# Filler matmuls on the tensor engine while a stage's first units wait for the normalised activations

A Trainium2 kernel in raw Bass, reviewed for correctness before it was run.

## The reference

~~~python
import math
import jax
import jax.numpy as jnp
from jax import lax
import numpy as np
import jax, jax.numpy as jnp
D_MODEL = 1024
BATCH = 1
SEQ = 512
DEPTH = 2
N_MIXERS = 2
POOL_WINDOWS = (2, 4, 8, 16)
N_POOL_GROUPS = len(POOL_WINDOWS)
POOL_GROUP_DIM = D_MODEL // N_POOL_GROUPS
HEAD_DIM = 64
N_HEADS = D_MODEL // HEAD_DIM
DIL_CONFIGS = ((128, 1), (512, 4), (2048, 16))
N_DIL_GROUPS = len(DIL_CONFIGS)
ATTN_WIDTH = N_HEADS * HEAD_DIM
QKV_WIDTH = N_DIL_GROUPS * 3 * ATTN_WIDTH
D_FF = 2816
MACARON_WEIGHT = 0.5
ALPHA = (2.0 * DEPTH) ** 0.25
BETA = (8.0 * DEPTH) ** -0.25
LN_EPS = 1e-5
MASK_VALUE = -1e30
def _alibi_slopes():
    n = N_DIL_GROUPS * N_HEADS
    s = 2.0 ** (-8.0 * np.arange(1, n + 1) / n)
    return s.reshape(N_DIL_GROUPS, N_HEADS).astype(np.float32)
def _layer_norm(x, g, b):
    x32 = x.astype(jnp.float32)
    mu = jnp.mean(x32, axis=-1, keepdims=True)
    var = jnp.mean(jnp.square(x32 - mu), axis=-1, keepdims=True)
    y = (x32 - mu) * lax.rsqrt(var + LN_EPS)
    return (y * g.astype(jnp.float32) + b.astype(jnp.float32)).astype(x.dtype)
def _swiglu(x, w_gate, w_up, w_down):
    return (jax.nn.silu(x @ w_gate) * (x @ w_up)) @ w_down
def _pool_mixer(x, w_in, w_group, scale, w_out):
    B, S, _ = x.shape
    u = (x @ w_in).reshape(B, S, N_POOL_GROUPS, POOL_GROUP_DIM).astype(jnp.float32)
    csum = jnp.concatenate([jnp.zeros_like(u[:, :1]), jnp.cumsum(u, axis=1)], axis=1)
    half = jnp.asarray([w // 2 for w in POOL_WINDOWS], dtype=jnp.int32)
    t = jnp.arange(S, dtype=jnp.int32)[:, None]
    lo = jnp.clip(t - half[None, :], 0, S)
    hi = jnp.clip(t + half[None, :], 0, S)
    gidx = jnp.arange(N_POOL_GROUPS)[None, :]
    win_sum = csum[:, hi, gidx] - csum[:, lo, gidx]
    mean = win_sum / (hi - lo).astype(jnp.float32)[None, :, :, None]
    mixed = (mean - u).astype(x.dtype)
    y = jnp.einsum('bsgc,gce->bsge', mixed, w_group).reshape(B, S, D_MODEL) * scale
    return y @ w_out
def _dilated_group(q, k, v, window, dilation, slopes):
    B, S, H, E = q.shape
    d = dilation
    L = S // d
    R = window // (2 * d)
    W = R
    nb = -(-L // W)
    Lp = nb * W
    def to_sub(a):
        return a.reshape(B, L, d, H, E).transpose(0, 2, 3, 1, 4)
    qs = jnp.pad(to_sub(q), ((0, 0),) * 3 + ((0, Lp - L), (0, 0))).reshape(B, d, H, nb, W, E)
    def windows(a):
        ap = jnp.pad(to_sub(a), ((0, 0),) * 3 + ((W, W + Lp - L), (0, 0)))
        ap = ap.reshape(B, d, H, nb + 2, W, E)
        return jnp.concatenate([ap[:, :, :, :-2], ap[:, :, :, 1:-1], ap[:, :, :, 2:]], axis=4)
    kw = windows(k)
    vw = windows(v)
    a_idx = jnp.arange(W)
    c_idx = jnp.arange(3 * W)
    n_idx = jnp.arange(nb)
    rel = c_idx[None, :] - W - a_idx[:, None]
    j = (n_idx[:, None, None] - 1) * W + c_idx[None, None, :]
    valid = (jnp.abs(rel)[None] <= R) & (j >= 0) & (j < L)
    dist = (d * jnp.abs(rel)).astype(jnp.float32)
    bias = -slopes[:, None, None] * dist[None]
    scores = jnp.einsum('bdhnqe,bdhnke->bdhnqk', qs.astype(jnp.float32),
                        kw.astype(jnp.float32)) * (E ** -0.5) + bias[:, None]
    scores = jnp.where(valid, scores, MASK_VALUE)
    lse = jax.nn.logsumexp(scores, axis=-1)
    p = jnp.exp(scores - lse[..., None])
    o = jnp.einsum('bdhnqk,bdhnke->bdhnqe', p, vw.astype(jnp.float32))
    o = o.reshape(B, d, H, Lp, E)[:, :, :, :L].transpose(0, 3, 1, 2, 4).reshape(B, S, H, E)
    lse = lse.reshape(B, d, H, Lp)[..., :L].transpose(0, 3, 1, 2).reshape(B, S, H)
    return o, lse
def _dilated_attention_mixer(x, w_qkv, w_out):
    B, S, _ = x.shape
    qkv = (x @ w_qkv).reshape(B, S, N_DIL_GROUPS, 3, N_HEADS, HEAD_DIM)
    slopes = jnp.asarray(_alibi_slopes())
    outs, lses = [], []
    for g, (window, dil) in enumerate(DIL_CONFIGS):
        o, l = _dilated_group(qkv[:, :, g, 0], qkv[:, :, g, 1], qkv[:, :, g, 2],
                              window, dil, slopes[g])
        outs.append(o)
        lses.append(l)
    wts = jax.nn.softmax(jnp.stack(lses), axis=0)
    o = jnp.sum(wts[..., None] * jnp.stack(outs), axis=0)
    return o.reshape(B, S, ATTN_WIDTH).astype(x.dtype) @ w_out
def first_inputs(seed: int = 0) -> dict:
    key = jax.random.key(seed)
    ks = jax.random.split(key, 16)
    n_pool = (DEPTH + 1) // 2
    n_attn = DEPTH // 2
    f32 = jnp.float32
    def nrm(k, shape, scale):
        return jax.random.normal(k, shape, f32) * scale
    return {
        "x": jax.random.normal(ks[0], (BATCH, SEQ, D_MODEL), f32),
        "ffn1_w_gate": nrm(ks[1], (DEPTH, D_MODEL, D_FF), D_MODEL ** -0.5),
        "ffn1_w_up": nrm(ks[2], (DEPTH, D_MODEL, D_FF), D_MODEL ** -0.5),
        "ffn1_w_down": nrm(ks[3], (DEPTH, D_FF, D_MODEL), BETA * D_FF ** -0.5),
        "ffn2_w_gate": nrm(ks[4], (DEPTH, D_MODEL, D_FF), D_MODEL ** -0.5),
        "ffn2_w_up": nrm(ks[5], (DEPTH, D_MODEL, D_FF), D_MODEL ** -0.5),
        "ffn2_w_down": nrm(ks[6], (DEPTH, D_FF, D_MODEL), BETA * D_FF ** -0.5),
        "ln_gain": 1.0 + nrm(ks[7], (DEPTH, 3, D_MODEL), 0.02),
        "ln_bias": nrm(ks[8], (DEPTH, 3, D_MODEL), 0.02),
        "pool_w_in": nrm(ks[9], (n_pool, D_MODEL, D_MODEL), D_MODEL ** -0.5),
        "pool_w_group": nrm(ks[10], (n_pool, N_POOL_GROUPS, POOL_GROUP_DIM, POOL_GROUP_DIM),
                            POOL_GROUP_DIM ** -0.5),
        "pool_scale": 1.0 + nrm(ks[11], (n_pool, D_MODEL), 0.1),
        "pool_w_out": nrm(ks[12], (n_pool, D_MODEL, D_MODEL), BETA * D_MODEL ** -0.5),
        "attn_w_qkv": nrm(ks[13], (n_attn, D_MODEL, QKV_WIDTH), D_MODEL ** -0.5),
        "attn_w_out": nrm(ks[14], (n_attn, ATTN_WIDTH, D_MODEL), BETA * ATTN_WIDTH ** -0.5),
    }
def first_block(x, ffn1_w_gate, ffn1_w_up, ffn1_w_down, ffn2_w_gate, ffn2_w_up, ffn2_w_down,
              ln_gain, ln_bias, pool_w_in, pool_w_group, pool_scale, pool_w_out,
              attn_w_qkv, attn_w_out):
    for i in range(DEPTH):
        h = _swiglu(x, ffn1_w_gate[i], ffn1_w_up[i], ffn1_w_down[i])
        x = _layer_norm(ALPHA * x + MACARON_WEIGHT * h, ln_gain[i, 0], ln_bias[i, 0])
        if i % N_MIXERS == 0:
            p = i // N_MIXERS
            m = _pool_mixer(x, pool_w_in[p], pool_w_group[p], pool_scale[p], pool_w_out[p])
        else:
            a = i // N_MIXERS
            m = _dilated_attention_mixer(x, attn_w_qkv[a], attn_w_out[a])
        x = _layer_norm(ALPHA * x + m, ln_gain[i, 1], ln_bias[i, 1])
        h = _swiglu(x, ffn2_w_gate[i], ffn2_w_up[i], ffn2_w_down[i])
        x = _layer_norm(ALPHA * x + MACARON_WEIGHT * h, ln_gain[i, 2], ln_bias[i, 2])
    return x
N_A = DEPTH // 2
N_B = DEPTH - N_A
N_META = 16
A_EXPAND = 128
A_HEADS = D_MODEL // A_EXPAND
A_DV = D_MODEL // A_HEADS
A_CHUNK = 64
B_HEADS = 16
B_HDIM = D_MODEL // B_HEADS
Q_BLOCK = 128
FG_BIAS_INIT = 2.0
D_FF_2 = ((8 * D_MODEL // 3 + 63) // 64) * 64
CONV_W = 3
EPS = 1e-6
def rmsnorm(x, g):
    xf = x.astype(jnp.float32)
    y = xf * lax.rsqrt(jnp.mean(xf * xf, axis=-1, keepdims=True) + EPS)
    return (y * g.astype(jnp.float32)).astype(x.dtype)
def causal_dwconv(u, w):
    C = u.shape[-1]
    return lax.conv_general_dilated(
        u, w[:, None, :].astype(u.dtype), window_strides=(1,),
        padding=[(CONV_W - 1, 0)], dimension_numbers=("NWC", "WIO", "NWC"),
        feature_group_count=C)
def conv_ffn(x, w_up, conv_w, w_down):
    u = causal_dwconv(x @ w_up, conv_w)
    gate, val = jnp.split(u, 2, axis=-1)
    return (jax.nn.silu(gate) * val) @ w_down
def gla_chunks(q, k, v, logf, s0):
    b = jnp.cumsum(logf, axis=3)
    b_last = b[..., -1:, :]
    q_in = q * jnp.exp(b)
    k_in = k * jnp.exp(-b)
    k_out = k * jnp.exp(b_last - b)
    C = q.shape[3]
    causal = jnp.tril(jnp.ones((C, C), dtype=bool))
    attn = jnp.where(causal, jnp.einsum("bhnck,bhnsk->bhncs", q_in, k_in), 0.0)
    o_intra = jnp.einsum("bhncs,bhnsv->bhncv", attn, v)
    dS = jnp.einsum("bhnck,bhncv->bhnkv", k_out, v)
    decay = jnp.exp(b_last[..., 0, :])
    def step(S, inp):
        d, ds = inp
        return d[..., :, None] * S + ds, S
    S_fin, S_in = lax.scan(step, s0, (jnp.moveaxis(decay, 2, 0), jnp.moveaxis(dS, 2, 0)))
    S_in = jnp.moveaxis(S_in, 0, 2)
    o_inter = jnp.einsum("bhnck,bhnkv->bhncv", q_in, S_in)
    return o_intra + o_inter, S_fin
def hgrn2_mixer(x, w_in, lb, head_gain, w_out):
    Bsz, T, _ = x.shape
    q, f_pre, i, g = jnp.split(x @ w_in, 4, axis=-1)
    f = lb + (1.0 - lb) * jax.nn.sigmoid(f_pre.astype(jnp.float32))
    logf = jnp.log(f)
    k = 1.0 - f
    def heads(t):
        return t.astype(jnp.float32).reshape(Bsz, T, A_HEADS, -1).transpose(0, 2, 1, 3)
    qh, kh, vh, lh = heads(q), heads(k), heads(i), heads(logf)
    def meta_part(t):
        return t[:, :, :N_META][:, :, None]
    def real_part(t):
        return t[:, :, N_META:].reshape(Bsz, A_HEADS, -1, A_CHUNK, t.shape[-1])
    s0 = jnp.zeros((Bsz, A_HEADS, A_EXPAND, A_DV), jnp.float32)
    o_meta, s_meta = gla_chunks(meta_part(qh), meta_part(kh), meta_part(vh), meta_part(lh), s0)
    o_real, _ = gla_chunks(real_part(qh), real_part(kh), real_part(vh), real_part(lh), s_meta)
    o = jnp.concatenate([o_meta.reshape(Bsz, A_HEADS, N_META, A_DV),
                         o_real.reshape(Bsz, A_HEADS, T - N_META, A_DV)], axis=2)
    o = o.transpose(0, 2, 1, 3)
    o = o * lax.rsqrt(jnp.mean(o * o, axis=-1, keepdims=True) + EPS)
    o = o * head_gain.astype(jnp.float32).reshape(A_HEADS, A_DV)
    o = o.reshape(Bsz, T, D_MODEL).astype(x.dtype) * jax.nn.silu(g)
    return o @ w_out
def shared_kv(h, kv_norm, kv_w, fg_b):
    Bsz, T, _ = h.shape
    proj = rmsnorm(h, kv_norm) @ kv_w
    k = proj[..., :D_MODEL].reshape(Bsz, T, B_HEADS, B_HDIM).transpose(0, 2, 1, 3)
    v = proj[..., D_MODEL:2 * D_MODEL].reshape(Bsz, T, B_HEADS, B_HDIM).transpose(0, 2, 1, 3)
    zf = proj[..., 2 * D_MODEL:].astype(jnp.float32) + fg_b.astype(jnp.float32)
    c = jnp.cumsum(jax.nn.log_sigmoid(zf), axis=1).transpose(0, 2, 1)
    return k, v, c
def fox_mixer(x, w_q, w_out, k, v, c):
    Bsz, T, _ = x.shape
    q = (x @ w_q).reshape(Bsz, T, B_HEADS, B_HDIM).transpose(0, 2, 1, 3)
    scale = 1.0 / np.sqrt(B_HDIM).astype(np.float32)
    bounds = [(0, N_META)] + [(N_META + n * Q_BLOCK, N_META + (n + 1) * Q_BLOCK)
                              for n in range((T - N_META) // Q_BLOCK)]
    outs = []
    for s, e in bounds:
        logits = jnp.einsum("bhqd,bhkd->bhqk", q[:, :, s:e], k[:, :, :e]).astype(jnp.float32) * scale
        logits = logits + (c[:, :, s:e, None] - c[:, :, None, :e])
        mask = jnp.arange(s, e)[:, None] >= jnp.arange(e)[None, :]
        p = jax.nn.softmax(jnp.where(mask, logits, -1e30), axis=-1)
        outs.append(jnp.einsum("bhqk,bhkd->bhqd", p.astype(v.dtype), v[:, :, :e]))
    o = jnp.concatenate(outs, axis=2).transpose(0, 2, 1, 3).reshape(Bsz, T, D_MODEL)
    return o @ w_out
def second_inputs(seed: int = 0) -> dict:
    key = jax.random.key(seed)
    ks = jax.random.split(key, 16)
    D = D_MODEL
    def nrm(k, shape, scale):
        return jax.random.normal(k, shape, jnp.float32) * scale
    return {
        "x": nrm(ks[0], (BATCH, SEQ, D), 1.0),
        "meta_tokens": nrm(ks[1], (N_META, D), 1.0),
        "norm_gains": 1.0 + nrm(ks[2], (DEPTH, 4, D), 0.05),
        "a_w_in": nrm(ks[3], (N_A, D, 4 * D), D ** -0.5),
        "a_lb_logits": nrm(ks[4], (N_A + 1, D), 0.1),
        "a_head_norm": 1.0 + nrm(ks[5], (N_A, D), 0.05),
        "a_w_out": nrm(ks[6], (N_A, D, D), D ** -0.5),
        "kv_norm": 1.0 + nrm(ks[7], (D,), 0.05),
        "kv_w": nrm(ks[8], (D, 2 * D + B_HEADS), D ** -0.5),
        "fg_b": FG_BIAS_INIT + nrm(ks[9], (B_HEADS,), 0.1),
        "b_w_q": nrm(ks[10], (N_B, D, D), D ** -0.5),
        "b_w_out": nrm(ks[11], (N_B, D, D), D ** -0.5),
        "ffn_w_up": nrm(ks[12], (DEPTH, D, 2 * D_FF_2), D ** -0.5),
        "ffn_conv": nrm(ks[13], (DEPTH, CONV_W, 2 * D_FF_2), CONV_W ** -0.5),
        "ffn_w_down": nrm(ks[14], (DEPTH, D_FF_2, D), D_FF_2 ** -0.5),
    }
def second_block(x, meta_tokens, norm_gains, a_w_in, a_lb_logits, a_head_norm, a_w_out,
              kv_norm, kv_w, fg_b, b_w_q, b_w_out, ffn_w_up, ffn_conv, ffn_w_down):
    Bsz = x.shape[0]
    meta = jnp.broadcast_to(meta_tokens[None].astype(x.dtype), (Bsz, N_META, D_MODEL))
    h = jnp.concatenate([meta, x], axis=1)
    lb_all = jnp.cumsum(jax.nn.softmax(a_lb_logits.astype(jnp.float32), axis=0), axis=0)
    k_sh = v_sh = c_sh = None
    for l in range(DEPTH):
        g = norm_gains[l]
        hn = rmsnorm(h, g[0])
        if l < N_A:
            mix = hgrn2_mixer(hn, a_w_in[l], lb_all[l], a_head_norm[l], a_w_out[l])
        else:
            if l == N_A:
                k_sh, v_sh, c_sh = shared_kv(h, kv_norm, kv_w, fg_b)
            j = l - N_A
            mix = fox_mixer(hn, b_w_q[j], b_w_out[j], k_sh, v_sh, c_sh)
        h = h + rmsnorm(mix, g[1])
        ff = conv_ffn(rmsnorm(h, g[2]), ffn_w_up[l], ffn_conv[l], ffn_w_down[l])
        h = h + rmsnorm(ff, g[3])
    return h[:, N_META:]
def setup_inputs(seed=0):
    out = dict(first_inputs(seed))
    for name, value in second_inputs(seed + 1).items():
        if name != "x":
            out[name + "_2"] = value
    return out
def reference(
    x, ffn1_w_gate, ffn1_w_up, ffn1_w_down, ffn2_w_gate, ffn2_w_up, ffn2_w_down, ln_gain,
    ln_bias, pool_w_in, pool_w_group, pool_scale, pool_w_out, attn_w_qkv, attn_w_out,
    meta_tokens_2, norm_gains_2, a_w_in_2, a_lb_logits_2, a_head_norm_2, a_w_out_2, kv_norm_2,
    kv_w_2, fg_b_2, b_w_q_2, b_w_out_2, ffn_w_up_2, ffn_conv_2, ffn_w_down_2,
):
    x = first_block(
        x, ffn1_w_gate, ffn1_w_up, ffn1_w_down, ffn2_w_gate, ffn2_w_up, ffn2_w_down, ln_gain,
        ln_bias, pool_w_in, pool_w_group, pool_scale, pool_w_out, attn_w_qkv, attn_w_out,
    )
    return second_block(
        x, meta_tokens_2, norm_gains_2, a_w_in_2, a_lb_logits_2, a_head_norm_2, a_w_out_2,
        kv_norm_2, kv_w_2, fg_b_2, b_w_q_2, b_w_out_2, ffn_w_up_2, ffn_conv_2, ffn_w_down_2,
    )
_drawn_inputs = setup_inputs
def setup_inputs(seed=0):
    import zlib
    import numpy as np
    out = dict(_drawn_inputs(seed))
    spreads = {}
    factors = {}
    for name, (base, spread) in spreads.items():
        noise = np.random.default_rng([zlib.crc32(name.encode()), seed]).standard_normal(out[name].shape)
        drawn = base * np.exp(spread * noise) if base else spread * noise
        out[name] = jnp.asarray(drawn.astype(out[name].dtype))
    for name, factor in factors.items():
        out[name] = (out[name] * factor).astype(out[name].dtype)
    return out
~~~

## The kernel before

This version passed the check below.

Parts that the change does not touch are left out, as marked.

~~~python
from contextlib import ExitStack
import numpy as np
import concourse.bass as bass
from concourse import mybir
F32 = mybir.dt.float32
F32R = mybir.dt.float32r
ACT = mybir.ActivationFunctionType
ALU = mybir.AluOpType
AX_X = mybir.AxisListType.X
P = 128
D = 1024
KD = D // P
S = 512
META = 16
T = S + META
FF = 2816
KF = FF // P
FF2 = 2752
RING = 4
AHEAD = 2
ALPHA = 4.0 ** 0.25
LN_EPS = 1e-5
EPS = 1e-6
POOL_WINDOWS = (2, 4, 8, 16)
PAD = 8
ON_SCALAR = (3, 7)
LATE = {1: 4, 3: 1}
K_CHUNKS = (8, 8, 6)
HEADS = 16
HD = 64
DIL = ((64, 1), (64, 4), (64, 16))
R4 = 4
NI = S // R4
MASKED = -1e30
CH = 64
FG = 32
FOX_JOBS = tuple((0, b) for b in range(5)) + tuple((1, b) for b in (0, 1, 2, 4, 3))
FOX_AT = {-(-16 * (m + 1) // len(FOX_JOBS)): m for m in range(len(FOX_JOBS))}
NCH = S // CH
# ... lines 40 to 51 left out
PARAM, N_PARAM = param_columns()
C_ID = 0
C_MEAN = C_ID + P
C_POOL = C_MEAN + P
C_BIAS = C_POOL + 4 * S
WIN = 2 * P
N_BIAS = 4 * WIN
C_SLOPE = C_BIAS + N_BIAS
C_CHUNK = C_SLOPE + HEADS
C_KEEP = C_CHUNK + T
C_CAUSAL = C_KEEP + S
N_CONST = C_CAUSAL + P
def constants():
# ... lines 65 to 73 left out
    c[:, C_BIAS:C_BIAS + 2 * WIN] = np.tile(np.where(dist <= DIL[0][0], -dist, MASKED), (1, 2))
# ... lines 75 to 80 left out
    c[:, C_BIAS + 2 * WIN:C_BIAS + 4 * WIN] = np.tile(far, (1, 2))
# ... lines 82 to 86 left out
    c[:, C_KEEP:C_KEEP + S] = np.tile(np.where(keep, np.finfo(np.float32).max, 0.0), (1, S // P))
# ... lines 88 to 158 left out
STAGES, UNITS = plan()
# ... lines 160 to 226 left out
def build(nc, wstream, xT, metaT, params, consts, out):
    with ExitStack() as ctx:
# ... lines 229 to 236 left out
        def sem(name):
            return ctx.enter_context(nc.semaphore(name))
# ... lines 239 to 246 left out
        par = at("par", [P, N_PARAM])
        ident = at("ident", [P, P])
        mean_w = at("mean_w", [P, P])
        slopes = at("slopes", [P, HEADS])
        stat = at("stat", [P, 8])
# ... lines 252 to 316 left out
        f_otok = at("f_otok", [P, 5, P])
        f_probT = at("f_probT", [P, 2, 5, P], offset=mixer0)
        f_prob = pair
        ps = ctx.enter_context(nc.psum_tensor("ps", [P, 8, 512], F32))
        s_load = [sem(f"s_load{i}") for i in range(RING)]
        s_init = sem("s_init")
        s_x = [[sem(f"s_x{h}{k}") for k in range(KD // 2)] for h in range(2)]
        s_tab = sem("s_tab")
        s_hi = sem("s_hi")
        s_lo = sem("s_lo")
        s_unit = sem("s_unit")
        s_evac = sem("s_evac")
        s_silu = sem("s_silu")
        s_hhi = sem("s_hhi")
        s_hlo = sem("s_hlo")
        s_sq = sem("s_sq")
        s_sum = sem("s_sum")
        s_za = sem("s_za")
        s_ua = sem("s_ua")
        s_stat = sem("s_stat")
        s_var = sem("s_var")
        s_cen = sem("s_cen")
        s_nrm = sem("s_nrm")
        s_aff = sem("s_aff")
        s_affs = sem("s_affs")
        s_affv = sem("s_affv")
        s_xhi = sem("s_xhi")
        s_xlo = sem("s_xlo")
        s_res = sem("s_res")
        s_eps = sem("s_eps")
        s_pad = sem("s_pad")
        s_win = sem("s_win")
        A = {name: sem("s_a_" + name) for name in (
            "vtr", "val", "score", "add", "top", "wide", "far", "top_all", "scoreT", "addT", "x",
            "exp", "pv", "rec", "att")}
        s_mixed = sem("s_mixed")
        s_sum2 = sem("s_sum2")
        s_rst = sem("s_rst")
        s_root1 = sem("s_root1")
        s_root2 = sem("s_root2")
        s_mx = sem("s_mx")
        s_add = sem("s_add")
        s_sqr = sem("s_sqr")
        s_sqp = sem("s_sqp")
        s_y = sem("s_y")
        s_zero = sem("s_zero")
        s_cv = sem("s_cv")
        s_gate = sem("s_gate")
        s_h = sem("s_h")
        G = {name: sem("s_g_" + name) for name in (
            "tab", "neg", "lb", "f", "k", "ln", "c", "eb", "enb", "d", "ed", "qin", "kin", "kout", "turn", "kt",
            "vt", "mt", "score", "clip", "at", "ds", "state", "o", "oe", "sq", "ms", "eps", "lnr", "rs", "og")}
        FX = {name: sem("s_f_" + name) for name in (
            "tab", "one", "c", "vtr", "val", "b", "score", "max", "exp", "pT", "pTe", "rec", "pv", "on", "oT", "oe")}
        s_out = sem("s_out")
        def two_banks(tok):
            return tok == T
        def psv(slot, tok=S):
            if two_banks(tok):
                return ps[:, 2 * slot:2 * slot + 2, 0:T // 2]
            return ps[:, 2 * slot, 0:S]
        def sbv(ap, tok=S):
            if two_banks(tok):
                return ap.rearrange("p (a b) -> p a b", a=2)
            return ap[:, META:T]
        def halves(tok):
            return [(0, 0, T // 2), (1, T // 2, T // 2)] if two_banks(tok) else [(0, META, S)]
        def half_of(tok, h):
            return (h * (T // 2), T // 2) if two_banks(tok) else (META + h * (S // 2), S // 2)
        def half_cols(tok, h):
            c0, n = half_of(tok, h)
            return slice(c0, c0 + n)
        def half_bank(slot, tok, h):
            return ps[:, 2 * slot + h, 0:half_of(tok, h)[1]]
        def beside(st, k, tile=None, split=None):
            two = (3, 6) if st["kind"] == "project2" else (2, 5)
            tiles, units = ({-1: (0, 1), two[0]: (2,), two[1]: (3,)},) * 2 \
                if len(st["chunks"]) == 1 else ({4: (0,)}, {0: (1,), 3: (2,), 5: (3,)})
            for q in tiles.get(k, ()) if tile else ():
                tile(q)
            for j in units.get(k, ()) if split else ():
                if j < st["lead"]:
                    u = st["u0"] + len(st["chunks"]) * KD + j
                    split(u, u % RING)
        def own_units(st):
            n = len(st["chunks"])
            return range(st["u0"] + n * (KD - st["halved"]) + AHEAD,
                         st["u0"] + n * KD + (st["lead"] > 0 and n * st["halved"] < RING))
        def par_of(name, k):
            return par[:, PARAM[name] + k:PARAM[name] + k + 1]
        def scaled_of(name, k):
            return scaled[:, PARAM[name] + k:PARAM[name] + k + 1]
        def by_residue(ap):
            return ap.rearrange("p (r i) -> p i r", r=R4)
        def in_order(ap):
            return ap.rearrange("p (i r) -> p i r", r=R4)
        def past(eng, s, n):
            if not (isinstance(n, int) and n < 1):
                eng.wait_ge(s, n)
        def window(b):
            return max(P * b - HD, 0), min(P * b + P + HD, S)
        def chunk_parts(c):
            if c < 2:
                return [(WIN * (r - 2 * c) + P * (g - 1), P, (r, g)) for r in (2 * c, 2 * c + 1) for g in (1, 2)]
            out, at_ = [], 0
            for b in (2 * c - 4, 2 * c - 3):
                lo, hi = window(b)
                out.append((at_, hi - lo, b))
                at_ += hi - lo
            return out
        def chunk_width(c):
            return sum(n for _, n, _ in chunk_parts(c))
        def chunk_bias(c):
            at_ = (2 * WIN, 2 * WIN, HD, 0)[c]
            return bias[:, at_:at_ + chunk_width(c)]
        def score_bank(c, half):
            return 2 + 2 * (c % 2) + half
        def attend_bank(w):
            return 2 * w if w < 4 else w % 2
        NJ = len(FOX_JOBS)
        def back(p, m, lag):
            if isinstance(p, int) and NJ * p + m < lag:
                return None
            return (p, m - lag) if m >= lag else (p - 1, m - lag + NJ)
        def fox_block(b):
            return (META + P * (b - 1), META + P * b) if b else (0, META)
        def out_count(p, m):
            return p * 5 + max(m - 4, 0)
        def by_bank(lo, hi):
            return [(c, min(hi, e) - c, b) for b, c, e in ((0, lo, 512), (1, max(lo, 512), hi)) if c < min(hi, e)]
        block = ctx.enter_context(nc.Block())
        @block.sync
        def _(sp):
            x_in = xT.rearrange("(k p) t -> p k t", p=P)
            sp.dma_start(raw[:, 0], wstream[0]).then_inc(s_load[0], 16)
            for h in range(2):
                for k in range(0, KD, 2):
                    sp.dma_start(res[:, k:k + 2, half_cols(S, h)], x_in[:, k:k + 2, h * (S // 2):(h + 1) * (S // 2)])\
                        .then_inc(s_x[h][k // 2], 16)
                    if h == 0 and k == 0:
                        sp.dma_start(raw[:, 1], wstream[1]).then_inc(s_load[1], 16)
                for u in (2, 3) if h == 0 else ():
                    sp.dma_start(raw[:, u], wstream[u]).then_inc(s_load[u], 16)
            for dst, src in ((par[:, :], params), (ident[:, :], consts[:, C_ID:C_ID + P]),
                             (mean_w[:, :], consts[:, C_MEAN:C_MEAN + P]),
                             (slopes[:, :], consts[:, C_SLOPE:C_SLOPE + HEADS]),
                             (res[:, :, 0:META], metaT.rearrange("(k p) t -> p k t", p=P))):
                sp.dma_start(dst, src).then_inc(s_init, 16)
            whole = UNITS // RING
            with sp.Fori(1, whole) as i:
                for j in range(RING):
                    sp.wait_ge(s_lo, i * RING + (j - RING + 1))
                    sp.dma_start(raw[:, j], wstream[bass.ds(i * RING + j, 1)].rearrange("a p k n -> (a p) k n"))\
                        .then_inc(s_load[j], 16)
            for u in range(whole * RING, UNITS):
                sp.wait_ge(s_lo, u - RING + 1)
                sp.dma_start(raw[:, u % RING], wstream[u]).then_inc(s_load[u % RING], 16)
            for h in range(2):
                c0, n = half_of(T, h)
                skip = META if h == 0 else 0
                for k in range(0, KD, 2):
                    sp.wait_ge(s_add, STAGES[-1]["a0"] - 2 * KD + KD * h + k + 2)
                    sp.dma_start(out.rearrange("(k p) t -> p k t", p=P)[:, k:k + 2, c0 + skip - META:c0 + n - META],
                                 res[:, k:k + 2, c0 + skip:c0 + n]).then_inc(s_out, 16)
            sp.wait_ge(s_out, KD * 16)
        @block.tensor
        def _(pe):
            x_src = (x_hi, x_lo)
            h_src = (h_hi, h_lo)
            def products(bank, slot, wt, src, k, c0, n, first, last):
                hi, lo = src
                for q, (w, x) in enumerate(((w_hi, hi), (w_lo, hi), (w_hi, lo))):
                    m = pe.matmul(ps[:, bank, 0:n], w[:, slot, wt, :], x[:, k, c0:c0 + n],
                                  start=first and q == 0, stop=last and q == 2)
                return m
            def unit(u, slot, tile_slot, tok, src, k0, kn, first=True, last=True, ready=None, between=None):
                pe.wait_ge(s_lo, u + 1)
                for k in range(kn):
                    if ready is not None:
                        pe.wait_ge(ready[0], ready[1] + k)
                    for a, c0, n in halves(tok):
                        m = products(2 * tile_slot + a, slot, k, src, k0 + k, c0, n,
                                     first and k == 0, last and k == kn - 1)
                    if k == kn - 1:
                        m.then_inc(s_unit, 1)
                    if between is not None:
                        between(k)
            late = []
            def first_units(st, count, tok):
                if st["t0"]:
                    pe.wait_ge(s_evac, st["t0"] - st["held"])
                    pe.wait_ge(s_za, st["z0"])
                groups = ((0, 1), (2, 3)) if count == 4 else ((0,), (1,))
                hi, lo = x_src
                x0 = st["x0"] - 2 * KD
                def product(h, j, k, w, x, start, stop):
                    c0, n = half_of(tok, h)
                    bank, at0 = (2 * j + h, 0) if two_banks(tok) else (2 * j, h * n)
                    return pe.matmul(ps[:, bank, at0:at0 + n], w[:, (st["u0"] + j) % RING, k, :],
                                     x[:, k, c0:c0 + n], start=start, stop=stop)
                for group, k, j in ((g, k, j) for g in groups for k in range(KD) for j in g):
                    if k == 0:
                        pe.wait_ge(s_lo, st["u0"] + j + 1)
                    if j == 0:
                        pe.wait_ge(s_xhi, x0 + k + 1)
                    product(0, j, k, w_hi, hi, k == 0, False)
                    product(0, j, k, w_lo, hi, False, False)
                    for f in late:
                        f(j, k)
                for k in range(KD):
                    pe.wait_ge(s_xlo, x0 + k + 1)
                    for j in range(count):
                        product(0, j, k, w_hi, lo, False, k == KD - 1)
                if st["t0"]:
                    pe.wait_ge(s_evac, st["t0"])
                for group, k, j in ((g, k, j) for g in groups for k in range(KD) for j in g):
                    if j == 0:
                        pe.wait_ge(s_xlo, x0 + KD + k + 1)
                    product(1, j, k, w_hi, hi, k == 0, False)
                    product(1, j, k, w_lo, hi, False, False)
                    m = product(1, j, k, w_hi, lo, False, k == KD - 1)
                    if k == KD - 1:
                        m.then_inc(s_unit, 1)
                late.clear()
            def glu(st):
                tok = T if st["kind"] == "glu2" else S
                first_units(st, RING, tok)
                with pe.Fori(1, 2 * KF // 4) as i:
                    for j in range(4):
                        u, t = st["u0"] + 4 * i + j, st["t0"] + 4 * i + j
                        pe.wait_ge(s_evac, t - RING + 1)
                        unit(u, (st["u0"] + j) % RING, j, tok, x_src, 0, KD)
            def project(st):
                chunks, tok, halved = st["chunks"], T if st["kind"] == "project2" else S, st["halved"]
                src = x_src if st.get("source") == "x" else h_src
                s_in, in0 = (s_xlo, st["x0"]) if src is x_src else (s_hlo, st["h0"])
                in0 -= sum(chunks)
                full = KD - halved
                steps = squared = 0
                for n in range(full):
                    pe.wait_ge(s_evac, st["t0"] + n - RING + 1)
                    k0 = 0
                    for c, kn in enumerate(chunks):
                        u = st["u0"] + len(chunks) * n + c
                        unit(u, u % RING, n % RING, tok, src, k0 + st.get("src0", 0), kn, c == 0, c == len(chunks) - 1,
                             ready=(s_in, in0 + k0 + 1) if n == 0 else None)
                        k0 += kn
                for h in range(2):
                    c0, width = half_of(tok, h)
                    for n in range(full, KD):
                        if h == 0:
                            pe.wait_ge(s_evac, st["t0"] + n - RING + 1)
                        k0 = 0
                        for c, kn in enumerate(chunks):
                            u = st["u0"] + len(chunks) * n + c
                            if h == 0:
                                pe.wait_ge(s_lo, u + 1)
                            for k in range(kn):
                                m = products(2 * (n % RING) + h, u % RING, k, src, st.get("src0", 0) + k0 + k,
                                             c0, width, k0 + k == 0, k0 + k == sum(chunks) - 1)
                                if k == kn - 1:
                                    m.then_inc(s_unit if h else s_ua, 1)
                                steps += h
                                if h and steps == 5:
                                    sums_of(st, 0)
                                if h and st.get("outs") and steps >= 20 and steps % 2 == 0 and squared < KD:
                                    squares_of(st, 0, [squared])
                                    squared += 1
                            k0 += kn
                if st.get("outs"):
                    squares_of(st, 0, range(squared, KD))
                if tok == S and st["scaled"]:
                    at1 = (0, 5) if halved == 1 else (0, 7)
                    late.append(lambda j, k: sums_of(st, 1) if (j, k) == at1 else None)
                else:
                    sums_of(st, 1)
                if st.get("outs"):
                    late.append(lambda j, k: squares_of(st, 1, [k]) if j == st["lead"] // 2 else None)
            def sums_of(st, h):
                full = KD - st["halved"]
                if st["kind"] == "project":
                    if not st["n0"]:
                        pe.wait_ge(s_init, 5 * 16)
                    for q in range(2):
                        pe.wait_ge(s_sum, st["q0"] + 2 * full + 2 * st["halved"] * (h + 1) + q)
                        pe.matmul(ps[:, h + 2 * q, 0:S // 2], mean_w[:, :], sums[:, q, half_cols(S, h)],
                                  start=True, stop=True).then_inc(s_stat, 1)
                else:
                    if st["halved"] == 1:
                        pe.wait_ge(s_evac, st["t0"] + 6)
                    elif h == 0:
                        pe.wait_ge(s_za, st["z0"] + 2)
                    else:
                        pe.wait_ge(s_evac, st["t0"] + 6)
                    pe.wait_ge(s_sum2, st["j0"] + 1 + full + st["halved"] * (h + 1))
                    pe.matmul(ps[:, h, 0:T // 2], mean_w[:, :], sums[:, 1, half_cols(T, h)], start=True, stop=True)\
                        .then_inc(s_rst, 1)
            def squares_of(st, h, tiles):
                for k in tiles:
                    pe.wait_ge(s_sqr, st["s0"] + KD * h + k + 1)
                    pe.matmul(ps[:, 2 + h, 0:T // 2], mean_w[:, :], pair[:, k % 2, half_cols(T, h)],
                              start=k == 0, stop=k == KD - 1).then_inc(s_sqp, 1)
            def renorm(st):
                squares_of(st, 0, range(KD))
                late.append(lambda j, k: squares_of(st, 1, [k]) if j == 1 else None)
            def pool_in(st):
                first_units(st, RING, S)
                for n in range(RING, KD):
                    u, t = st["u0"] + n, st["t0"] + n
                    pe.wait_ge(s_evac, t - RING + 1)
                    unit(u, u % RING, n % RING, S, x_src, 0, KD)
            def pool_group(st):
                for v in range(2):
                    u = st["u0"] + v
                    pe.wait_ge(s_lo, u + 1)
                    for w in range(KD):
                        n, k = 4 * v + w // 2, 4 * v + 2 * (w // 4) + w % 2
                        t = st["t0"] + n
                        if k % 2 == 0:
                            pe.wait_ge(s_evac, t - RING + 1)
                        pe.wait_ge(s_hlo, st["h0"] - KD + k + 1)
                        m = products(2 * (n % RING), u % RING, w, h_src, k, META, S, k % 2 == 0, k % 2 == 1)
                    m.then_inc(s_unit, 1)
            def attend1(st):
                def head(half):
                    return slice(HD * half, HD * half + HD)
                def turn_values(p, g):
                    v = 3 * p + g
                    pe.wait_ge(s_evac, st["t0"] + 9 * p + 7 + g)
                    if v >= 1:
                        pe.wait_ge(A["val"], v)
                    if p >= 1:
                        pe.wait_ge(A["att"], 2 * p)
                    for i in range(R4):
                        m = pe.transpose(ps[:, 6 + g % 2, i * P:(i + 1) * P], vT[:, v % 2, i * P:(i + 1) * P],
                                         ident[:, :])
                    m.then_inc(A["vtr"], 1)
                def chunk(p, c, swap, done):
                    buf = p % 2
                    for at_, n, what in chunk_parts(c):
                        for half in range(2):
                            hs = head(half)
                            if c < 2:
                                r, g = what
                                q, k = (qk[hs, buf, 2 * g + x, r * P:(r + 1) * P] for x in (0, 1))
                                own, other = (k, q) if swap else (q, k)
                            else:
                                lo, hi = window(what)
                                own = qk[hs, buf, swap, P * what:P * what + P]
                                other = qk[hs, buf, 1 - swap, lo:hi]
                            m = pe.matmul(ps[:, score_bank(c, half), at_:at_ + n], own, other, start=True, stop=True)
                    m.then_inc(done, 1)
                def scores(p, c):
                    if c == 0:
                        pe.wait_ge(s_evac, st["t0"] + 9 * p + 6)
                    if c < 2 and p >= 1:
                        pe.wait_ge(A["addT"], 8 * p)
                    if c >= 2:
                        pe.wait_ge(A["add"], 8 * p + 2 * c - 2)
                    chunk(p, c, 0, A["score"])
                def widen(p):
                    for kind in range(2):
                        for half in range(2):
                            if kind == 0:
                                pe.wait_ge(A["top"], 8 * p + 7 + half)
                            for b in range(R4):
                                n = (1 - kind) * R4 + b
                                m = pe.transpose(ps[:, 2 + 2 * kind + half, b * P:(b + 1) * P],
                                                 top_q[:, half, n:n + 1].to_broadcast([P, P]), ident[:, :])
                            m.then_inc(A["wide"], 1)
                def scores_turned(p, c):
                    if c < 2:
                        pe.wait_ge(A["top_all"], 2 * p + 2)
                    else:
                        pe.wait_ge(A["addT"], 8 * p + 2 * c - 2)
                    chunk(p, c, 1, A["scoreT"])
                def weigh(p, half, near):
                    out = ps[:, 6 + half, :]
                    if not near:
                        pe.wait_ge(A["val"], 3 * p + 3)
                        for r in range(R4):
                            if r % 2 == 0:
                                pe.wait_ge(A["exp"], 8 * p + r + half + 1)
                        for g in (1, 2):
                            for r in range(R4):
                                pe.matmul(out[:, r * P:(r + 1) * P], val[:, r, g, HD * half:HD * half + P],
                                          probT[:, half, r // 2, WIN * (r % 2) + P * (g - 1):WIN * (r % 2) + P * g],
                                          start=(g, r) == (1, 0), stop=False, skip_group_check=True)
                        return
                    by_r = out.rearrange("p (r i) -> p r i", r=R4)
                    for c in (2, 3):
                        pe.wait_ge(A["exp"], 8 * p + 2 * c + half + 1)
                        for at_, n, b in chunk_parts(c):
                            lo, hi = window(b)
                            m = pe.matmul(by_r[:, :, lo // R4:hi // R4], val[:, b, 0, HD * half:HD * half + P],
                                          probT[:, half, c, at_:at_ + n].rearrange("p (r i) -> p r i", r=R4),
                                          start=False, stop=(c, b) == (3, 3), skip_group_check=True)
                    m.then_inc(A["pv"], 1)
                def second_part(p, t):
                    if t in (4, 8, 13, 18):
                        scores_turned(p, (4, 8, 13, 18).index(t))
                    if t == 24:
                        weigh(p, 0, False)
                    if t == 30:
                        weigh(p, 0, True)
                    if t == 33:
                        weigh(p, 1, False)
                    if t == 36:
                        weigh(p, 1, True)
# ... lines 726 to 754 left out
            def hgrn(st):
# ... lines 756 to 758 left out
                def turn_and_score(n):
# ... lines 760 to 767 left out
                    for b in range(4):
                        pe.transpose(ps[:, 4, P * b:P * b + P], g_kout[:, cols(b)], ident[:, :])
                    for b in range(4):
                        pe.transpose(ps[:, 5, P * b:P * b + P], g_v[:, cols(b)], ident[:, :])
                    pe.transpose(ps[0:META, 6, 0:P], g_kout[:, 0:META], ident[:, :])
                    pe.transpose(ps[0:META, 6, P:2 * P], g_v[:, 0:META], ident[:, :]).then_inc(G["turn"], 1)
                    for b in range(4):
                        pe.matmul(ps[:, 7, P * b:P * b + P], g_kin[:, cols(b)], g_qin[:, cols(b)],
# ... lines 776 to 789 left out
                def outputs(n):
                    pe.wait_ge(G["state"], NCH * (n + 1))
                    pe.matmul(ps[:, 6, 0:META], g_mt[:, 1, :], g_atm[:, :], start=True, stop=True)
                    for b in range(4):
                        pe.matmul(ps[:, 7, P * b:P * b + P], g_vt[:, b, :], g_at[:, b, :], start=True, stop=False)
                        for j in (2 * b, 2 * b + 1):
                            m = pe.matmul(ps[:, 7, CH * j:CH * j + CH], g_state[:, j, :],
                                          g_qin[:, META + CH * j:META + CH * j + CH], start=False, stop=j == 2 * b + 1)
                    m.then_inc(G["o"], 1)
                def mean_square(n):
                    pe.wait_ge(G["sq"], n + 1)
                    for a, c0, w in halves(T):
                        m = pe.matmul(ps[:, 4 + a, 0:w], mean_w[:, :], pair[:, 0, c0:c0 + w], start=True, stop=True)
                    m.then_inc(G["ms"], 1)
                def step(n, odd, before, before2):
# ... lines 805 to 807 left out
                    for j in range(2 if start else 0, 4):
# ... lines 809 to 813 left out
                        if j >= 1 and before:
                            (turn_and_score, state_steps, outputs)[j - 1](n - 1)
                step(0, 0, False, False)
                step(1, 1, True, False)
                step(2, 0, True, True)
                step(3, 1, True, True)
# ... lines 820 to 827 left out
            def fox_values(st):
                def turn(v):
# ... lines 830 to 832 left out
                    for b in range(4):
                        pe.transpose(ps[:, 4 + v % 2, P * b:P * b + P],
                                     pair[:, v % 2, META + P * b:META + P * b + P], ident[:, :])
                    pe.transpose(ps[0:META, 6 + v % 2, 0:P], pair[:, v % 2, 0:META], ident[:, :])\
                        .then_inc(FX["vtr"], 1)
                first_units(st, 2, T)
# ... lines 839 to 844 left out
            def fox(st):
                def head(half):
                    return slice(HD * half, HD * half + HD)
                def scores(p, m, buf):
# ... lines 849 to 860 left out
                    for c, n, k in by_bank(0, nk):
                        pe.matmul(at_bank(P, c, n, k), f_a[:, q0:q0 + P], f_b[:, half, c:c + n],
                                  start=True, stop=False)
                    for c, n, k in by_bank(nk - own, nk):
                        pe.matmul(at_bank(own, c, n, k), ident[0:own, 0:own],
                                  f_mask[0:own, c - nk + own:c - nk + own + n], start=False, stop=False)
                    for c, n, k in by_bank(0, nk):
                        mm = pe.matmul(at_bank(P, c, n, k), f_qk[hs, buf, 1, q0:q0 + P], f_qk[hs, buf, 0, c:c + n],
                                       start=False, stop=True)
                    mm.then_inc(FX["score"], 1)
                def turn(p, m):
                    pe.wait_ge(FX["exp"], NJ * p + m + 1)
                    past(pe, FX["pTe"], NJ * p + m)
                    mm = pe.transpose(ps[0:META, 5, 0:P], f_prob[:, m % 2, 0:META], ident[:, :])
                    for j in range(FOX_JOBS[m][1]):
                        mm = pe.transpose(ps[:, 4, P * j:P * j + P],
                                          f_prob[:, m % 2, META + P * j:META + P * j + P], ident[:, :])
                    mm.then_inc(FX["pT"], 1)
                def turn_out(p, m):
                    pe.transpose(ps[:, 7, P:2 * P], f_otok[:, FOX_JOBS[m][1], :], ident[:, :]).then_inc(FX["oT"], 1)
                def weigh(p, m):
                    half, b = FOX_JOBS[m]
# ... lines 883 to 885 left out
                    for j in range(b):
                        mm = pe.matmul(ps[:, 7, 0:HD], f_probT[:, m % 2, 1 + j, :], f_val[:, j, cols],
                                       start=False, stop=j == b - 1)
                    mm.then_inc(FX["pv"], 1)
                def job(p, m, buf, only_from=0):
# ... lines 891 to 915 left out
                pe.wait_ge(s_hlo, st["h0"])
                pair_step(0, 0, 0, False)
                pair_step(1, 1, 1, True)
                pair_step(2, 2, 0, True)
# ... lines 920 to 934 left out
        def _(act):
# ... lines 936 to 1222 left out
            def hgrn(st):
# ... lines 1224 to 1283 left out
                act.activation(g_lb[:, 0:2, :], g_lb[:, 0:2, :], ACT.Exp).then_inc(G["lb"], 1)
                step(0, 0, False, False)
                step(1, 1, True, False)
                step(2, 0, True, True)
                step(3, 1, True, True)
# ... lines 1289 to 1321 left out
            def fox(st):
# ... lines 1323 to 1345 left out
                def pair_step(p, q, buf, jobs):
                    for c in range(1, 2 * KD + 1):
# ... lines 1348 to 1356 left out
                        if jobs and c in FOX_AT:
                            job(p - 1, FOX_AT[c])
                pair_step(0, 0, 0, False)
                pair_step(1, 1, 1, True)
                pair_step(2, 2, 0, True)
# ... lines 1362 to 1379 left out
        def _(dve):
# ... lines 1381 to 1757 left out
            def hgrn(st):
# ... lines 1759 to 1867 left out
                dve.wait_ge(G["neg"], 1)
                step(0, 0, False, False)
                step(1, 1, True, False)
                step(2, 0, True, True)
                step(3, 1, True, True)
# ... lines 1873 to 1928 left out
            def fox(st):
                def key_side(p, half):
                    dve.tensor_scalar(f_b[:, half, :], f_c[:, :],
                                      ident[:, bass.ds(2 * p + (FG + half), 1)],
                                      ident[:, bass.ds(2 * p + half, 1)], ALU.mult, ALU.add)\
                        .then_inc(FX["b"], 1)
                def job(p, m, only_from=0):
# ... lines 1936 to 1981 left out
                key_side(0, 0)
                pair_step(0, 0, False)
                pair_step(1, 1, True)
                pair_step(2, 2, True)
# ... lines 1986 to 2079 left out
def kernel(**inputs):
    import concourse.bacc as bacc
    from concourse.bass_utils import run_bass_kernel_spmd
    arrays = host_arrays({k: np.asarray(v) for k, v in inputs.items()})
    nc = bacc.Bacc("TRN2", target_bir_lowering=False, num_devices=1)
    args = [nc.dram_tensor(k, a.shape, F32, kind="ExternalInput").ap() for k, a in arrays.items()]
    out = nc.dram_tensor("out", (D, S), F32, kind="ExternalOutput").ap()
# ... lines 2087 to 2090 left out
~~~

## The change

At a stage boundary the tensor engine waits on `s_xhi` while the other engines finish the normalisation, and idle gaps let its clock gate fall back to half rate. The change adds `keep_busy`, which issues small 128×128 matmuls of two resident constants: three when a stage's `first_units` begins, and two before each later wait for an activation tile. Their product goes to a part of PSUM bank 4 that holds nothing live at that moment and that nobody reads. The first stage is skipped through `st["t0"]`, because the constants are still being loaded then.

~~~diff
--- before.py
+++ after.py
@@ -513,12 +513,19 @@
                     c0, n = half_of(tok, h)
                     bank, at0 = (2 * j + h, 0) if two_banks(tok) else (2 * j, h * n)
                     return pe.matmul(ps[:, bank, at0:at0 + n], w[:, (st["u0"] + j) % RING, k, :],
                                      x[:, k, c0:c0 + n], start=start, stop=stop)
+                def keep_busy(times):
+                    for _ in range(times if st["t0"] else 0):
+                        pe.matmul(ps[:, 4, T // 2:T // 2 + P], ident[:, :], mean_w[:, :], start=False, stop=False,
+                                  skip_group_check=True)
+                keep_busy(3)
                 for group, k, j in ((g, k, j) for g in groups for k in range(KD) for j in g):
                     if k == 0:
                         pe.wait_ge(s_lo, st["u0"] + j + 1)
                     if j == 0:
+                        if k:
+                            keep_busy(2)
                         pe.wait_ge(s_xhi, x0 + k + 1)
                     product(0, j, k, w_hi, hi, k == 0, False)
                     product(0, j, k, w_lo, hi, False, False)
                     for f in late:
~~~

## The check

The check is the build for the chip, then a run in the instruction-level simulator with its race detector on. The run must end, and the outputs must be finite and agree with the reference within bounds. The ways it can end:

A. it passes
B. a data race: two accesses to the same memory (SBUF, PSUM or DRAM) that nothing orders, a PSUM bank conflict among them
C. a semaphore race: a wait that different increments can meet, or an increment or clear that is not ordered with a wait and can change what the wait sees
D. deadlock or hang: instructions wait on each other for ever, whether the build finds the cycle, the simulator stops, or the run times out
E. NaN or inf turns up in an output or on the way
F. wrong values: finite, but they differ from the reference by more than the check allows
G. a read of memory that was never written or still holds another tile's data, or an access out of bounds
H. the build refuses the kernel: no space, an operand or instruction that the hardware rules do not allow, or a check of the builder such as low-precision accumulation
I. the chip stops the program with an error

## The review, before the run

**What is added.** Each `first_units` call with nonzero `st["t0"]` issues 3 + 2·7 = 17 matmuls. `if j == 0` holds only in the first group, so all of them precede the group that contains j = 2. They carry no wait and no increment, so no semaphore count changes and no new wait cycle can form.

**Bank 4 against earlier readers (the main risk).** The target is `ps[:, 4, 264:392]`, and a tensor write beside a Vector or Scalar read of bank 4 would be a conflict. The fillers come before the `s_xhi` wait that used to precede every write here, so the earlier waits must suffice.
- Bank 4 is slot 2, used by project tiles 2 and 6. `LATE = {1: 4, 3: 1}` suggests the halved counts.
- With three chunks, only tile 7 is halved (banks 6 and 7). Tiles 2 and 6 are full and covered by `s_evac >= t0 - held` if `held` is the halved count.
- With one chunk, tile 2 is full and covered the same way. Tile 6 puts its first half in bank 4, covered by `pe.wait_ge(s_za, st["z0"])`. Its second half goes to bank 5, which the fillers do not touch.
- `held` and `z0` are set in code not shown. Independently, `sums_of(st, 0)` precedes `first_units` in the PE stream. It waits on `s_sum` or `s_sum2` for all full tiles and all first halves, so those tiles should have left PSUM by then.

**Bank 4 against concurrent statistics.** `sums_of` writes banks 0–3 (`h + 2 * q`) or 0–1. `squares_of` writes banks 2–3. Late calls inside the loop use the same banks. None is bank 4.

**Bank 4 against this stage's own products.**
- With S tokens, j = 2 uses columns 0:256 and later 256:512, so the second half overlaps the fillers. Both begin with `start=True` at k = 0, after the last filler in PE order, so the stale sum is overwritten.
- With T tokens, bank 4 holds only columns 0:264, and the filler starts exactly at 264.
- With `count == 2`, bank 4 is not a product bank. The later transposes into it and the hgrn outputs there are fresh writes.
- The groups of `weigh`, which omit `start` partway, use banks 6 and 7.

**Written bits.** The Trainium skill's PSUM page says a matmul without the first flag clears no bits; it adds where the bit is set and overwrites where it is clear. `start=False` therefore cannot damage a group on other columns of the bank. Where it adds, the data come from earlier finite results, since the first S stage wrote all 512 columns of bank 4. No NaN is picked up, and no reader takes these columns before a rewrite.

**Operands.** `ident` and `mean_w` are both `[P, P]` with the same default dtype. Both are already used as matmul or transpose operands and neither is rewritten in the code shown. Their load is ordered by `pe.wait_ge(s_init, 5 * 16)` in the first project's `sums_of`, earlier in the PE stream than any filler.

**Shape and build.** The output is 128 fp32 columns inside one 512-column bank. `skip_group_check=True` is already used in `weigh`, including on matmuls with `start=False, stop=False`. The difference here is that the group never gets a stop. A normal `start=True` or a transpose follows in the bank; if the flag did not fully exempt the filler, an open-group complaint could appear there.

**Older contents of columns 264:392.** Attention scores, hgrn transposes and fox probabilities use them. Their readers finish before the following project can get its inputs, so PE order carries the dependence.

**Numerics.** No output depends on the filler.

**Least trust:** the early `keep_busy(3)`, which relies on `held` and `z0` covering bank 4, and next the never-stopped group.

A 0.86, B 0.06, C 0.01, D 0.01, E 0.01, F 0.02, G 0.01, H 0.02, I 0.00
Forecast: A.

## The result

The version passed the check. It also gave the right result on a Trainium2 chip.

## An earlier try

An earlier version of this change failed with a data race:

~~~text
PsumBankConflict: PSUM bank conflict (core 0): PE WRITE(ps) and the earlier Activation READ(ps) both use PSUM bank 0, partitions 0-31, and nothing orders them: the earlier instruction is Activation instruction #139 and engine PE is only synchronized with Activation instructions through #137. Two engines may not access one 2048-byte PSUM bank within the same 32-partition quadrant at the same time, reads included and whether or not their bytes overlap (here partitions 0-127 on Activation and 0-127 on PE): the bank is one single-ported RAM per partition and the hardware does not arbitrate. On trn2 the NEFF runs to completion and NRT reports TRAINIUM_NC_ERROR_TYPE_PSUM_COLLISION (NRT_EXEC_COMPLETED_WITH_ERR, code 1004), a colliding read can return corrupted data and a colliding Activation or DVE write is mostly dropped; measured for every pairing of a PE write, an Activation read or write and a DVE read or write in one block, clean across quadrants and across banks. Order the two with a semaphore wait, or put them on different banks. (neuron-cc's scheduler fences such pairs, in a pass concourse does not run; Tile serializes the accesses to each PSUM bank.)
[cut]
~~~

From that version to this one:

~~~diff
--- before.py
+++ after.py
@@ -510,19 +510,19 @@
                 hi, lo = x_src
                 x0 = st["x0"] - 2 * KD
                 def product(h, j, k, w, x, start, stop):
                     c0, n = half_of(tok, h)
                     bank, at0 = (2 * j + h, 0) if two_banks(tok) else (2 * j, h * n)
                     return pe.matmul(ps[:, bank, at0:at0 + n], w[:, (st["u0"] + j) % RING, k, :],
                                      x[:, k, c0:c0 + n], start=start, stop=stop)
                 def keep_busy(times):
                     for _ in range(times if st["t0"] else 0):
-                        pe.matmul(ps[:, 0, T // 2:T // 2 + P], ident[:, :], mean_w[:, :], start=False, stop=False,
+                        pe.matmul(ps[:, 4, T // 2:T // 2 + P], ident[:, :], mean_w[:, :], start=False, stop=False,
                                   skip_group_check=True)
                 keep_busy(3)
                 for group, k, j in ((g, k, j) for g in groups for k in range(KD) for j in g):
                     if k == 0:
                         pe.wait_ge(s_lo, st["u0"] + j + 1)
                     if j == 0:
                         if k:
                             keep_busy(2)
                         pe.wait_ge(s_xhi, x0 + k + 1)
~~~

## Which parts matter

Each of these was run through the same check:

- the change without its part at lines 521 to 521 (from `pe.wait_ge(s_xhi, x0 + k + 1)`) of the kernel before: passed the check

## Why

The decisive place is the early `keep_busy(3)`. It writes PSUM before this stage's first wait on `s_xhi`, so only the waits ahead of it in the tensor engine's stream can order it against reads by other engines.

**Why bank 0 failed.** The earlier try differed in one token: `ps[:, 0, ...]` instead of `ps[:, 4, ...]`. The tool reported a PE write and an earlier Activation read on bank 0 with "nothing orders them".

The unchanged code narrows it down. The first real product also writes bank 0, after `pe.wait_ge(s_xhi, x0 + k + 1)`, and the kernel before the change passed. The fillers from `keep_busy(2)` come after that wait too. The one filler that runs ahead of it is `keep_busy(3)`.

Bank 0 also receives statistics: `sums_of(st, 0)` writes `ps[:, h + 2 * q, 0:S // 2]` or `ps[:, h, 0:T // 2]`. Those results feed the normalisation that produces `x_hi`, so waiting for `x_hi` implies they have been read. The unordered read is therefore most likely the read of that statistic. The Activation code for the boundary is left out and the tool text does not name the instruction's purpose, so this is an inference.

**Why bank 4 holds.** The statistics matmuls of a stage boundary use banks 0 to 3 only: `h + 2 * q` and `h` in `sums_of`, and `2 + h` in `squares_of`. (`mean_square` in `hgrn` uses banks 4 and 5, but inside its own stage.) At a boundary after a project stage, bank 4 was last used by tiles 2 and 6 of that stage, since 6 % RING = 2 and 2·2 = 4.

Two waits above the filler look meant to cover their readers: `pe.wait_ge(s_evac, st["t0"] - st["held"])` and `pe.wait_ge(s_za, st["z0"])`. The first pass for j = 2 also writes bank 4 ahead of `pe.wait_ge(s_evac, st["t0"])`, but it comes after all eight `s_xhi` waits, so the old kernel does not show by itself that these two waits are enough. The values of `held` and `z0` are set in code left out. The pass, with the race detector on, shows that the waits ahead of the fillers are enough for bank 4 here; the `s_sum` or `s_sum2` wait in `sums_of(st, 0)` is another of them, and which one does the ordering is not shown.

**This stage's own sums.** All fillers come before the group that holds j = 2, whose first product at k = 0 has start set in each pass. With one-bank tokens the second pass writes columns 256:512 and so overwrites the filler's 264:392. With two-bank tokens the live columns are 0:264 and the filler writes 264:392. With `count == 2`, bank 4 takes no product from `first_units`.

**Values.** A filler adds or overwrites with finite constants, and no reader shown takes these columns before a fresh write. `ident` and `mean_w` are loaded before the first filler, by `pe.wait_ge(s_init, 5 * 16)` in the first project, and `if st["t0"]` skips the first stage.

**The part left out.** Without the insertion before the `s_xhi` wait, the change still passed. So the pass does not depend on `keep_busy(2)`; the bank 0 version without it was not run. A version with only `keep_busy(2)` was not run.

**Small slips.**
- Bank 0 is shown to break it. Banks 1 to 3 also hold statistics (not run).
- Bank 5 would be doubtful after a one-chunk project that defers `sums_of(st, 1)` to `late`. The second half of tile 6 lands there, and the wait for the full `t0` count comes only later (not run).
- Calling `keep_busy(3)` above the `if st["t0"]` waits would take away the cover of those two waits (not run).

**Not settled.** No timing is shown, so nothing tells whether the fillers keep the array's clock up. What Activation instruction #139, the one that read bank 0, computes is not shown either.

## On a chip

The version also gave the right result on a Trainium2 chip, so correctness is not left open for that run. Whether the fillers shorten the idle gaps enough for the clock gate that the Trainium skill describes under "TensorE: Matmul & The Clock Gate" is a matter of timing, and nothing shown measures it.

## The review in hindsight

The forecast was right. Two steps decided it: "None is bank 4" for the statistics, and the cover of tiles 2 and 6 by `s_evac` and `s_za`. It also named the early `keep_busy(3)` as the place of least trust, and that is where the bank 0 try must have raced.

The paragraph on statistics is right for bank 4. It lists who writes banks 0 to 3 and does not ask who reads them, which is the question that bank 0 raises. The earlier try failed on a read by another engine that nothing ordered with the tensor engine's write. The contrast is that the read of bank 0 was not ordered by the waits ahead of the fillers, most likely because it is ordered through `s_xhi`, while the readers of bank 4 are ordered by waits already passed.

The fallback "those tiles should have left PSUM by then" infers from `s_sum` that the PSUM reads are done, without a line that shows it. The old kernel gives no firmer argument: its first-pass product for j = 2 writes bank 4 before the wait for the full `t0` count, but after all eight `s_xhi` waits, so it does not test `held` and `z0` alone.

The doubt about the never-stopped group was closed by the pass.

## What to carry to other kernels

When instructions are moved or added ahead of a wait, list what that wait ordered besides its obvious operand, and check each PSUM bank the new instructions touch against it. A write that nobody reads still needs its bank free: the Trainium skill's "PSUM — Partial Sum Buffer" page counts any two engines on one bank and quadrant at the same time as a collision, whichever columns they use. For filler work, check that the bank's last readers are covered by waits already passed, that it holds no statistics still to be read, and that the filler's columns hold no live sum and get a fresh write before anyone reads them.
